# A change to a kernel

A Trainium2 kernel in raw Bass. Each change is traced through the code before it is run; then its result is given, and at the end why.

## The inputs

From the reference program:

~~~python
D_MODEL = 1024
BATCH = 1
SEQ = 256
DEPTH = 2
GRID_W = 64
N_HEADS = 16
N_KV_HEADS = 4
HEAD_DIM = D_MODEL // N_HEADS
GROUP = N_HEADS // N_KV_HEADS
Q_BLOCK = 128
ROPE_THETA = 10000.0
ATTN_QKV = N_HEADS * HEAD_DIM + 2 * N_KV_HEADS * HEAD_DIM
GLA_HEADS = 4
GLA_DK = D_MODEL // 2 // GLA_HEADS
GLA_DV = D_MODEL // GLA_HEADS
GLA_QK = GLA_HEADS * GLA_DK
GLA_V = GLA_HEADS * GLA_DV
GATE_RANK = 16
GATE_TAU = 16.0
GLA_CHUNK = 64
GLA_IN = 2 * GLA_QK + 2 * GLA_V + 2 * GATE_RANK
D_FF = 4 * D_MODEL
N_MIXERS = 2
N_ATTN = (DEPTH + 1) // 2
N_GLA = DEPTH // 2
EPS = 1e-6
N_ATTN_HEADS = 8
ATTN_HEAD_DIM = 64
ATTN_WIDTH = N_ATTN_HEADS * ATTN_HEAD_DIM
MOBA_BLOCK = 256
MOBA_TOPK = 3
Q_CHUNK = 16
CONV_WIDTH = 512
CONV_K = 3
N_BRANCH = 2
SPLIT_SIZES = (ATTN_WIDTH, ATTN_WIDTH, ATTN_WIDTH, CONV_WIDTH, CONV_WIDTH, CONV_WIDTH, D_MODEL, D_MODEL)
IN_COLS = sum(SPLIT_SIZES)
SPLIT_POINTS = tuple(int(s) for s in np.cumsum(SPLIT_SIZES)[:-1])
PEER_HEADS = 8
def setup_inputs(seed=0):
    out = dict(first_inputs(seed))
    for name, value in second_inputs(seed + 1).items():
        if name != "x":
            out[name + "_2"] = value
    return out
def setup_inputs(seed=0):
    import zlib
    import numpy as np
    out = dict(_drawn_inputs(seed))
    spreads = {}
    factors = {'attn_q_norm': 3.731, 'attn_k_norm': 3.43, 'norm2_g_2': 2.878, 'final_g_2': 2.91}
    for name, (base, spread) in spreads.items():
        noise = np.random.default_rng([zlib.crc32(name.encode()), seed]).standard_normal(out[name].shape)
        drawn = base * np.exp(spread * noise) if base else spread * noise
        out[name] = __import__('jax').numpy.asarray(drawn.astype(out[name].dtype))
    for name, factor in factors.items():
        out[name] = (out[name] * factor).astype(out[name].dtype)
    return out
~~~

## The kernel

This version passes the check below. Parts that the changes do not touch are left out, as marked.

~~~python
import math
from contextlib import ExitStack, contextmanager
import numpy as np
import concourse.bass as bass
from concourse import mybir
ALU = mybir.AluOpType
ACT = mybir.ActivationFunctionType
AX = mybir.AxisListType
F32 = mybir.dt.float32
F32R = mybir.dt.float32r
U32 = mybir.dt.uint32
P = 128
D = 1024
S = 256
T = S // P
# ... lines 16 to 18 left out
SLOTS = 4
# ... lines 20 to 23 left out
QK_HEADS = N_HEADS + N_KV
GLA_H, GLA_DK, GLA_DV, CHUNK, RANK = 4, 128, 256, 64, 16
# ... lines 26 to 31 left out
PH, NKEYS, DKEY, TOPK = 8, 128, 128, 16
EXPERTS = NKEYS * NKEYS
STAGE_SEMS = 150
# ... lines 35 to 37 left out
SHIFT1, SCALE1, GATE1, SHIFT2, SCALE2, GATE2 = range(6)
# ... lines 39 to 59 left out
class Stage:
    def __init__(self, nc, K, mem, name):
        K.stages += 1
        self.nc, self.K, self.mem, self.name, self.used = nc, K, mem, f"{name}{K.stages}", 0
    def sb(self, name, shape, dt=F32):
        return self.mem.enter_context(self.nc.sbuf_tensor(f"{self.name}_{name}", shape, dt))
    def ps(self, name, shape, dt=F32):
        return self.mem.enter_context(self.nc.psum_tensor(f"{self.name}_{name}", shape, dt))
    def sem(self, name):
        self.used += 1
        return self.mem.enter_context(self.nc.semaphore(f"{self.name}_{name}", num=STAGE_SEMS + self.used - 1))
    def pool_sem(self, name):
        self.K.pool_sems += 1
        return self.mem.enter_context(self.nc.semaphore(f"{self.name}_{name}",
# ... lines 74 to 84 left out
def ring_view(K, slot, k=KC):
    return K.ring[:, slot, :].rearrange("p (k n) -> p k n", k=k)
def begin_ring(nc, K):
    K.loaded = K.used = 0
    nc.all_engine_barrier(sems_to_clear=range(K.ring_in[0].num, K.ada_out.num + 1))
def start_panels(dma, K, panels, split_done=None, first=None):
    for src, k in panels:
        before = K.loaded - SLOTS
# ... lines 93 to 96 left out
        dma.dma_start(ring_view(K, K.loaded % SLOTS, k), src).then_inc(K.ring_in[K.loaded % SLOTS], 16)
# ... lines 98 to 110 left out
    pe.matmul(out, at(lhs.hi), to(rhs.hi), start=start, stop=False, **more)
    pe.matmul(out, at(lhs.hi), to(rhs.lo), start=False, stop=False, **more)
    return pe.matmul(out, at(lhs.lo), to(rhs.hi), start=False, stop=stop, **more)
def setup(nc, K, A, first_panels):
    with stage(nc, K, "setup") as st:
        rows = st.sb("rows", [KC, P])
        cols = st.ps("cols", [P, HALF])
        loaded, made, turned, gpsimd_own = map(st.sem, ("loaded", "made", "turned", "gpsimd_own"))
        with nc.Block(no_gpsimd_drain=True) as block:
# ... lines 120 to 135 left out
            def _(pe):
                pe.wait_ge(loaded, 16 * 2)
                pe.wait_ge(made, 1)
                pe.transpose(cols[:, 0:KC], rows[:], K.ident[0:KC, 0:KC]).then_inc(turned, 1)
# ... lines 140 to 143 left out
def row_of(K, layer, n):
    return K.ada_dram[layer, n:n + 1, :].partition_broadcast(P)
class Conditions:
    def __init__(self, st, K, csum, bias, layer):
        self.K, self.csum, self.source, self.layer = K, csum, bias, layer
# ... lines 149 to 153 left out
    def sync_end(self, sp):
        sp.wait_ge(self.added, 1)
        sp.dma_start(self.K.ada_dram[self.layer], self.sum[:]).then_inc(self.K.ada_out, 16)
        sp.wait_ge(self.K.ada_out, 16 * (self.layer + 1))
# ... lines 158 to 173 left out
def norm(nc, K, gain=None, hT=None, out=None, panels=()):
    with stage(nc, K, "norm") as st:
        xn = st.sb("xn", [P, T, D])
        rows = st.sb("rows", [P, D]) if gain is not None else K.mod[:, 0, :]
        ssq, ms, std, rstd = (st.sb(n, [P, T]) for n in ("ssq", "ms", "std", "rstd"))
        tp = st.ps("tp", [P, 2 * T, HALF])
        squares = tp[:].rearrange("p (t b) n -> p t (b n)", t=T)
        squared, ms_done, std_done, scaled, xn_done, turned, hi_done, loaded, stored, dve_own = map(
            st.sem, ("squared", "ms_done", "std_done", "scaled", "xn_done", "turned", "hi_done", "loaded",
# ... lines 183 to 185 left out
        with nc.Block(no_gpsimd_drain=True) as block:
            @block.sync
            def _(sp):
                if gain is not None:
                    sp.dma_start(rows[:], gain.partition_broadcast(P)).then_inc(loaded, 16)
                start_panels(sp, K, panels)
                if out is not None:
                    for t in range(T):
                        sp.wait_ge(xn_done, 2 * t + 2)
                        sp.dma_start(out[0][t * P:(t + 1) * P, :], xn[:, t, :]).then_inc(stored, 16)
                    sp.wait_ge(stored, 16 * T)
            @block.scalar
            def _(act):
                act.activation(squares[:, 1, :], K.x[:, 1, :], ACT.Square, accum_out=ssq[:, 1:2]).then_inc(squared, 1)
                act.wait_ge(ms_done, 1)
                act.activation(std[:], ms[:], ACT.Sqrt).then_inc(std_done, 1)
# ... lines 202 to 205 left out
            def _(dve):
# ... lines 207 to 215 left out
                for t in range(T):
                    for f in (0, HALF):
                        dve.scalar_tensor_tensor(
                            out=xn[:, t, f:f + HALF], in0=K.x[:, t, f:f + HALF], scalar=rstd[:, t:t + 1],
                            in1=rows[:, f:f + HALF], op0=ALU.mult,
                            op1=ALU.mult).then_inc(xn_done if gain is not None else scaled, 1)
                    for f in (0, HALF) if gain is None else ():
                        dve.wait_ge(scaled, 2 * t + f // HALF + 1)
                        dve.tensor_tensor(xn[:, t, f:f + HALF], xn[:, t, f:f + HALF], K.mod[:, 1, f:f + HALF],
                                          ALU.add).then_inc(xn_done, 1)
# ... lines 226 to 229 left out
            def _(pe):
                for n in range(2 * T if hT else 0):
                    t, h = n // 2, n % 2
                    pe.wait_ge(xn_done, n + 1)
# ... lines 234 to 237 left out
def between_blocks(nc, K, A, hT, csum):
    with stage(nc, K, "bridge") as st:
        xn = st.sb("xn", [P, T, D])
        rows, scale = (st.sb(n, [P, D]) for n in ("rows", "scale"))
        ssq, ms, std, rstd = (st.sb(n, [P, 2, T]) for n in ("ssq", "ms", "std", "rstd"))
# ... lines 243 to 245 left out
        (squared, ms_done, std_done, x_done, scaled, xn_done, turned, hi_done, rows_in, mod_in, dve_own) = map(
            st.sem, ("squared", "ms_done", "std_done", "x_done", "scaled", "xn_done", "turned", "hi_done",
# ... lines 248 to 250 left out
        with nc.Block(no_gpsimd_drain=True) as block:
            @block.sync
            def _(sp):
                sp.dma_start(rows[:], A.final_norm.rearrange("(a n) -> a n", a=1).partition_broadcast(P)
                             ).then_inc(rows_in, 16)
                sp.wait_ge(K.ada_out, 16)
                sp.dma_start(K.mod[:, 0, :], A.norm1_g_2[0:1, :].partition_broadcast(P)).then_inc(mod_in, 16)
                sp.dma_start(scale[:], row_of(K, 0, SCALE1)).then_inc(mod_in, 16)
                sp.dma_start(K.mod[:, 1, :], row_of(K, 0, SHIFT1)).then_inc(mod_in, 16)
# ... lines 260 to 262 left out
            def _(act):
# ... lines 264 to 266 left out
                act.activation(std[:, 0, :], ms[:, 0, :], ACT.Sqrt).then_inc(std_done, 1)
                for t in range(T):
                    act.wait_ge(x_done, t + 1)
# ... lines 270 to 272 left out
                act.activation(std[:, 1, :], ms[:, 1, :], ACT.Sqrt).then_inc(std_done, 1)
# ... lines 274 to 277 left out
            def _(dve):
# ... lines 279 to 286 left out
                for t in range(T):
                    dve.scalar_tensor_tensor(out=K.x[:, t, :], in0=K.x[:, t, :], scalar=rstd[:, 0, t:t + 1],
                                             in1=rows[:], op0=ALU.mult, op1=ALU.mult).then_inc(x_done, 1)
                dve.wait_ge(mod_in, 16 * 3)
# ... lines 291 to 296 left out
                dve.wait_ge(x_done, T)
                for t in range(T):
                    for f in (0, HALF):
                        dve.scalar_tensor_tensor(
                            out=xn[:, t, f:f + HALF], in0=K.x[:, t, f:f + HALF], scalar=rstd[:, 1, t:t + 1],
                            in1=K.mod[:, 0, f:f + HALF], op0=ALU.mult, op1=ALU.mult).then_inc(scaled, 1)
                    for f in (0, HALF):
                        dve.wait_ge(scaled, 2 * t + f // HALF + 1)
                        dve.tensor_tensor(xn[:, t, f:f + HALF], xn[:, t, f:f + HALF], K.mod[:, 1, f:f + HALF],
                                          ALU.add).then_inc(xn_done, 1)
# ... lines 307 to 312 left out
            def _(pe):
                side.tensor(pe)
                for n in range(2 * T):
                    t, h = n // 2, n % 2
                    pe.wait_ge(xn_done, n + 1)
# ... lines 318 to 321 left out
def split_piece(act, K, w, i, c, piece, piece_free, hi_done):
    if c == 0:
        act.wait_ge(K.ring_in[i % SLOTS], arrived(i))
# ... lines 325 to 334 left out
def project(nc, K, lhs, kinds, evacuate, own_panels=(), following=()):
    panels = take_panels(K, len(kinds))
# ... lines 337 to 388 left out
def rope(nc, K, qkv, qT, kT, A, side_of):
    QK = QK_HEADS * HD
    with stage(nc, K, "rope") as st:
# ... lines 392 to 398 left out
        ms, std, rstd = (st.sb(n, [P, T, QK_HEADS]) for n in ("ms", "std", "rstd"))
        tp = st.ps("tp", [P, 6, HALF])
        loaded, squared, ms_done, std_done, rotated, turned, moved, dve_own = map(
            st.sem, ("loaded", "squared", "ms_done", "std_done", "rotated", "turned", "moved", "dve_own"))
        with nc.Block(no_gpsimd_drain=True) as block:
            @block.sync
            def _(sp):
                sp.dma_start(gains[:, 0, :], A.attn_q_norm[0:1, :].partition_broadcast(P)).then_inc(loaded, 16)
                sp.dma_start(gains[:, 1, :], A.attn_k_norm[0:1, :].partition_broadcast(P)).then_inc(loaded, 16)
# ... lines 408 to 412 left out
            def _(act):
                for t in range(T):
                    act.activation(squares[:, t, :], qkv[:, t, 0:QK], ACT.Square).then_inc(squared, 1)
                for t in range(T):
                    act.wait_ge(ms_done, t + 1)
                    act.activation(std[:, t, :], ms[:, t, :], ACT.Sqrt).then_inc(std_done, 1)
# ... lines 419 to 474 left out
def attend(nc, K, heads, scale, q_of, k_of, v_of, oT):
    B = 3
    with stage(nc, K, "attend") as st:
# ... lines 478 to 483 left out
        scored, shift_done, exp_done, normed, turned, moved, pv_done, o_hi, o_moved, dve_own = map(
            st.sem, ("scored", "shift_done", "exp_done", "normed", "turned", "moved",
                     "pv_done", "o_hi", "o_moved", "dve_own"))
        with nc.Block(no_gpsimd_drain=True) as block:
            @block.tensor
            def _(pe):
# ... lines 490 to 496 left out
                def transposes(h):
# ... lines 498 to 500 left out
                    for t in range(T):
                        for k in range(T):
                            mm = pe.transpose(turn[:, h % 2, k, t * P:(t + 1) * P],
                                              probs[:, h % B, t, k * P:(k + 1) * P], K.ident[:])
# ... lines 505 to 577 left out
def mlp(nc, K, hT, w_in, w_out, conditions, following=()):
    PAIRS = D_FF // HALF
# ... lines 580 to 582 left out
    panels = take_panels(K, 2 * PAIRS)
    slot_in, slot_out = ([(panels[0] + 2 * g + o) % SLOTS for g in range(2)] for o in range(2))
    at_in, at_out = ([arrived(panels[0] + 2 * g + o) for g in range(2)] for o in range(2))
    assert K.loaded == panels[0] + SLOTS
    K.loaded = panels[0] + 2 * PAIRS
# ... lines 588 to 590 left out
    with stage(nc, K, "mlp") as st:
# ... lines 592 to 612 left out
        with nc.Block(no_gpsimd_drain=True) as block:
# ... lines 614 to 627 left out
            def _(pool):
                def load(n, slot):
                    src = w_ada.rearrange("(a k p) n -> p a k n", a=2, p=P)[:, slot, :, bass.ds(n * HALF, HALF)]
                    pool.dma_start(ada_half[:, slot, :, :], src).then_inc(ada_in[slot], 16)
                for slot in range(2):
                    load(0, slot)
                with pool.Fori(1, HALVES // 2) as j:
                    for slot in range(2):
                        pool.wait_ge(summed, STEPS * (2 * j + (slot - 1)))
                        load(j, slot)
            @block.tensor
            def _(pe):
                for t in range(T):
                    for b in range(2):
                        pe.matmul(acc[:, t, b, :], K.ident[:], K.x[:, t, b * HALF:(b + 1) * HALF],
# ... lines 643 to 700 left out
            def _(dve):
                own = Chain(dve, dve_own)
                with dve.Fori(0, TURNS) as i:
# ... lines 704 to 718 left out
                    def condition(step):
                        half, k = step // STEPS, step % STEPS
                        slot = half % 2
                        if k == 0:
                            dve.wait_ge(ada_in[slot], 48 * i + 16 * (half // 2 + 1))
# ... lines 724 to 726 left out
                        row = slot * STEPS + k
                        if row == 0:
                            ins = dve.tensor_scalar(to, ada_half[:, slot, k, :], ccols[:, 0:1], None, ALU.mult)
                        else:
                            ins = dve.scalar_tensor_tensor(out=to, in0=ada_half[:, slot, k, :],
# ... lines 732 to 752 left out
class Tail:
    def __init__(self, st, K, sums, bank, xn, squares, rows, hT):
        self.K, self.sums, self.bank, self.xn, self.squares, self.rows, self.hT = K, sums, bank, xn, squares, rows, hT
        self.ssq = st.sb("tail_ssq", [P, T, 2])
        self.ms, self.std, self.rstd = (st.sb(f"tail_{n}", [P, T]) for n in ("ms", "std", "rstd"))
        (self.summed, self.added, self.squared, self.ms_done, self.std_done, self.xn_done, self.turned, self.hi_done,
         self.rows_in) = map(st.sem, ("tail_summed", "tail_added", "tail_squared", "tail_ms_done", "tail_std_done",
                                      "tail_xn_done", "tail_turned", "tail_hi_done", "tail_rows_in"))
    def sync(self, sp, gain):
        sp.dma_start(self.rows, gain.partition_broadcast(P)).then_inc(self.rows_in, 16)
# ... lines 763 to 780 left out
    def transposes(self, pe, t):
        for h in range(2):
            pe.wait_ge(self.xn_done, 2 * t + h + 1)
            for k in range(4):
                f = (4 * h + k) * P
                mm = pe.transpose(self.bank(2 * t + h)[:, k * P:(k + 1) * P], self.xn[:, t, f:f + P], self.K.ident[:])
            mm.then_inc(self.turned, 1)
    def scalar(self, act):
# ... lines 789 to 793 left out
        def root(t):
            act.wait_ge(self.ms_done, t + 1)
            act.activation(self.std[:, t:t + 1], self.ms[:, t:t + 1], ACT.Sqrt).then_inc(self.std_done, 1)
# ... lines 797 to 810 left out
    def vector(self, dve, own):
# ... lines 812 to 820 left out
        def scaled(t):
            dve.wait_ge(self.std_done, t + 1)
            own(dve.reciprocal(self.rstd[:, t:t + 1], self.std[:, t:t + 1]))
            if t == 0:
                dve.wait_ge(self.rows_in, 16)
            for f in (0, HALF):
                dve.scalar_tensor_tensor(out=self.xn[:, t, f:f + HALF], in0=self.K.x[:, t, f:f + HALF],
                                         scalar=self.rstd[:, t:t + 1], in1=self.rows[:, f:f + HALF], op0=ALU.mult,
                                         op1=ALU.mult).then_inc(self.xn_done, 1)
# ... lines 830 to 847 left out
def gla(nc, K, A, memory, csum, gain, own_panels, out_panels, following):
    KINDS = ("k", "q", "v", "v", "gate", "gate")
    PANELS = len(KINDS)
# ... lines 851 to 854 left out
    panels = take_panels(K, PANELS + 2)
# ... lines 856 to 858 left out
    with stage(nc, K, "gla") as st:
# ... lines 860 to 863 left out
        which = st.sb("which", [P, 2])
        decay = st.sb("decay", [P, 2, GLA_H, N_CHUNKS])
        out_gain = st.sb("out_gain", [P, GLA_DV])
        ssq, ms, std, rstd = (st.sb(n, [P, GLA_H, T]) for n in ("ssq", "ms", "std", "rstd"))
        sums = st.ps("sums", [P, 2, T, HALF])
        more = st.ps("more", [P, 4, HALF])
        v = K.mod
        q, k = (csum[:, a:a + D].rearrange("p (t n) -> p t n", t=T) for a in (4 * D, 5 * D))
        tail = Tail(st, K, sums, lambda n: more[:, n, :], v, gate, csum[:, 5 * D:6 * D], hT)
        with ExitStack() as early:
            def first(name, shape):
                return early.enter_context(nc.sbuf_tensor(f"{st.name}_{name}", shape, F32))
# ... lines 876 to 913 left out
        def source(p):
            if p < PIECES_IN:
                return panels[p // 4], p % 4
            n, c = chunk_order(p - PIECES_IN)
            return panels[PANELS + n], c
        with nc.Block(no_gpsimd_drain=True) as block:
            @block.sync
            def _(sp):
# ... lines 922 to 928 left out
                sp.dma_start(out_gain[:], A.gla_out_norm[0:1, :].partition_broadcast(P)).then_inc(small_in, 16)
                sp.wait_ge(cond_added, 1)
                sp.dma_start(K.ada_dram[0], cond_sum).then_inc(K.ada_out, 16)
                start_panels(sp, K, own_panels, split_done, panels[0])
# ... lines 933 to 935 left out
                start_panels(sp, K, out_panels, split_done, panels[0])
                start_panels(sp, K, following[0:2], split_done, panels[0])
                sp.wait_ge(split_done, ALL)
                start_panels(sp, K, following[2:4], split_done, panels[0])
# ... lines 940 to 965 left out
            def _(pe):
# ... lines 967 to 1009 left out
                def transposes(m, n):
# ... lines 1011 to 1017 left out
                    for h in range(GLA_H):
                        mm = pe.transpose(turn(n)[:, h * P:(h + 1) * P], grown(n)[m][:, h * P:(h + 1) * P], K.ident[:])
# ... lines 1020 to 1062 left out
                def turn_out(half):
# ... lines 1064 to 1066 left out
                    for t in range(T):
                        pe.wait_ge(ready, 2 * half + t + 1)
                        for j in range(4):
                            f = 4 * half + j
                            mm = pe.transpose(more[:, 2 * half + t, j * P:(j + 1) * P],
                                              o[:, t, f // 2, f % 2 * P:(f % 2 + 1) * P], K.ident[:])
# ... lines 1073 to 1125 left out
            def _(act):
                own = Chain(act, act_own)
                def split(p):
                    i, c = source(p)
                    if c == 0:
                        act.wait_ge(K.ring_in[i % SLOTS], arrived(i))
                    if p >= BUFFERS:
                        act.wait_ge(piece_used, p - BUFFERS + 1)
                    act.activation(w.hi[:, p % BUFFERS, :], K.ring[:, i % SLOTS, c * PIECE:(c + 1) * PIECE],
# ... lines 1135 to 1182 left out
                for p in range(ALL):
# ... lines 1184 to 1186 left out
                    if p == 6:
                        take_out(0)
                        act.wait_ge(K.ada_out, 16)
# ... lines 1190 to 1210 left out
                    if p == 22:
                        act.wait_ge(ms_done, 1)
                        act.activation(std[:], ms[:], ACT.Sqrt).then_inc(std_done, 1)
# ... lines 1214 to 1221 left out
            def _(dve):
                own = Chain(dve, dve_own)
                def lower(p):
                    i, c = source(p)
                    dve.wait_ge(hi_done, p + 1)
                    rest_of(dve, w.lo[:, p % BUFFERS, :], K.ring[:, i % SLOTS, c * PIECE:(c + 1) * PIECE],
# ... lines 1228 to 1302 left out
                for p in range(ALL):
# ... lines 1304 to 1313 left out
                    if p == 22:
# ... lines 1315 to 1318 left out
                        own(dve.reciprocal(rstd[:], std[:]))
# ... lines 1320 to 1328 left out
def residual(nc, K, lhs, hT, gain, following):
    panels = take_panels(K, 2)
    BUFFERS = 4
    with stage(nc, K, "residual") as st:
        w = Parts(st.mem, nc, st.name, [P, BUFFERS, PIECE])
        rows = st.sb("rows", [P, D])
        xn, squares = (st.sb(n, [P, T, D]) for n in ("xn", "squares"))
# ... lines 1336 to 1338 left out
        tail = Tail(st, K, sums, lambda n: tp[:, n, :], xn, squares, rows[:], hT)
        with nc.Block(no_gpsimd_drain=True) as block:
            @block.sync
            def _(sp):
                tail.sync(sp, gain)
                sp.wait_ge(split_done, 8)
                start_panels(sp, K, following, split_done, panels[0])
# ... lines 1346 to 1358 left out
            def _(act):
                for p in range(8):
                    n, c = chunk_order(p)
                    i = panels[n]
                    if c == 0:
                        act.wait_ge(K.ring_in[i % SLOTS], arrived(i))
                    if p >= BUFFERS:
                        act.wait_ge(piece_used, p - BUFFERS + 1)
                    act.activation(w.hi[:, p % BUFFERS, :], K.ring[:, i % SLOTS, c * PIECE:(c + 1) * PIECE],
# ... lines 1368 to 1370 left out
            def _(dve):
                own = Chain(dve, dve_own)
                for p in range(8):
                    n, c = chunk_order(p)
                    dve.wait_ge(hi_done, p + 1)
                    rest_of(dve, w.lo[:, p % BUFFERS, :],
                            K.ring[:, panels[n] % SLOTS, c * PIECE:(c + 1) * PIECE],
                            w.hi[:, p % BUFFERS, :]).then_inc(split_done, 1)
                tail.vector(dve, own)
def block_one(nc, K, A, memory):
# ... lines 1381 to 1383 left out
    def wide(w, panels):
        return [(columns(w, n), KC) for n in panels]
# ... lines 1386 to 1396 left out
    norm(nc, K, gain(0, 0), hT=hT, panels=wide(w_qkv, range(3)) + wide(w_o, range(1)))
    with ExitStack() as mem:
        def sb(name, shape):
            return mem.enter_context(nc.sbuf_tensor(name, shape, F32))
# ... lines 1401 to 1413 left out
        residual(nc, K, hT, hT, gain(1, 0), following=pairs(0, range(1, 2)))
    with nc.sbuf_tensor("csum0", [P, ADA], F32) as csum:
        mlp(nc, K, hT, A.mlp_w_in[0], A.mlp_w_out[0], conditions(0, csum), following=wide(w_gla, (1, 0, 2, 3)))
        norm(nc, K, gain(0, 1), hT=hT)
        gla(nc, K, A, memory, csum, gain(1, 1), own_panels=wide(w_gla, (4, 5)),
            out_panels=wide(A.gla_w_o[0], range(2)), following=pairs(1, range(2)))
    with nc.sbuf_tensor("csum1", [P, ADA], F32) as csum:
        mlp(nc, K, hT, A.mlp_w_in[1], A.mlp_w_out[1], conditions(1, csum), following=wide(A.w_in_2[0], range(SLOTS)))
# ... lines 1422 to 1424 left out
        self.K = K
# ... lines 1426 to 1437 left out
def mix(nc, K, A, l, hT, shared, keysT, own_panels, following):
    kinds = ["q", "k", "v", "b", "c", "h", 0, 1, 2, 3]
    PANELS = len(kinds)
    panels = take_panels(K, PANELS + 2)
# ... lines 1442 to 1446 left out
    with stage(nc, K, "mix") as st:
        turned = {n: st.sb(n, [P, 4, S]) for n in ("q", "k", "b", "c", "h")}
# ... lines 1449 to 1474 left out
        def head_at(slot, after):
            h, r = divmod(slot - FIRST - after, EVERY)
            return h if r == 0 and 0 <= h < MH else None
        def head(a, h):
            return turned[a][h % 2 * HD:h % 2 * HD + HD, h // 2, :]
        def score_of(h):
            return scores[:, h % 2, :].rearrange("p (t n) -> p t n", t=T)
        with nc.Block(no_gpsimd_drain=True) as block:
# ... lines 1483 to 1488 stand in the diff
                start_panels(sp, K, own_panels, split_done, panels[0])
                start_panels(sp, K, following, split_done, panels[0])
            @block.gpsimd
            def _(pool):
                own = Chain(pool, pool_own)
                pool.wait_ge(bank_free, 2 * 6)
                own(pool.tensor_tensor(z[:], turned["c"][:], turned["h"][:], ALU.mult))
                pool.wait_ge(cols_moved, 1)
# ... lines 1497 to 1506 left out
            def _(pe):
# ... lines 1508 to 1517 left out
                def transposes(h):
# ... lines 1519 to 1521 left out
                    for t in range(T):
                        for k in range(T):
                            mm = pe.transpose(turn[:, k, t * P:(t + 1) * P], probs[:, h % 2, t, k * P:(k + 1) * P],
                                              K.ident[:])
# ... lines 1526 to 1537 left out
                def turn_keys(n):
# ... lines 1539 to 1543 left out
                    for m in range(4):
                        mm = pe.transpose(scores[:, n % 2, m * P:(m + 1) * P], keys[:, 4 * n + m, :], K.ident[:])
                    mm.then_inc(keys_turned, 1)
                for slot in range(4 * PANELS):
                    n, c = divmod(slot, 4)
                    if n >= 2 and c == 0:
                        pe.wait_ge(bank_free, 2 * (n - 2) + 2)
                    pe.wait_ge(split_done, slot + 1)
                    a = slot % BUFFERS
# ... lines 1553 to 1567 left out
                    if slot == 0:
                        pe.wait_ge(small_in, 16)
                        pe.transpose(scores[:, 0, 0:12], conv_rows[:], K.ident[0:12, 0:12]).then_inc(cols_done, 1)
                    if slot in (2, 3, 5, 7):
                        turn_keys((2, 3, 5, 7).index(slot))
                    if head_at(slot, 0) is not None:
                        score(head_at(slot, 0))
                    if head_at(slot, 4) is not None:
                        transposes(head_at(slot, 4))
                    if head_at(slot, 6) is not None:
                        weigh(head_at(slot, 6))
# ... lines 1579 to 1599 left out
                for t in range(T):
                    pe.wait_ge(gated, t + 1)
                    for b in range(2):
                        for k in range(4):
                            f = (4 * b + k) * P
                            mm = pe.transpose(sums[:, t, b, k * P:(k + 1) * P], gates[:, 0, t, f:f + P], K.ident[:])
                        mm.then_inc(back, 1)
            @block.scalar
            def _(act):
                def split(p):
                    i, c = panels[p // 4], p % 4
                    if c == 0:
                        act.wait_ge(K.ring_in[i % SLOTS], arrived(i))
                    if p >= BUFFERS:
                        act.wait_ge(piece_used, p - BUFFERS + 1)
                    act.activation(w.hi[:, p % BUFFERS, :], K.ring[:, i % SLOTS, c * PIECE:(c + 1) * PIECE],
# ... lines 1616 to 1677 left out
            def _(dve):
                own = Chain(dve, dve_own)
                def lower(p):
                    i, c = panels[p // 4], p % 4
                    dve.wait_ge(hi_done, p + 1)
                    rest_of(dve, w.lo[:, p % BUFFERS, :], K.ring[:, i % SLOTS, c * PIECE:(c + 1) * PIECE],
# ... lines 1684 to 1730 left out
def experts(nc, K, A, l, shared, keysT, following=()):
    VS = 8
# ... lines 1733 to 1737 left out
    out_panels, panels = take_panels(K, 2), take_panels(K, SLOTS)
    queries = [(A.w_query_2[l][:, n * HALF:(n + 1) * HALF].rearrange("(k p) n -> p k n", p=P), KC) for n in (2, 3)]
    steps = [(c, t) for t in range(T) for c in range(4)] + [(c, None) for c in range(4, 2 * PH)]
    with stage(nc, K, "experts") as st:
        yT = shared[:].rearrange("p r n -> p (r n)").rearrange("p (k n) -> p k n", k=KC)
        u_first = st.sb("u_first", [P, 2, D])
        xn = st.sb("xn", [P, T, D])
        h2T = st.sb("h2T", [P, KC, S])
        scores = st.sb("scores", [P, T, PH, 2 * NKEYS])
        v_slot = st.sb("v_slot", [P, VS, D])
# ... lines 1748 to 1762 left out
        ssq, base, std, rstd = (st.sb(n, [P, 2 * T]) for n in ("ssq", "base", "std", "rstd"))
        diagonal = [st.sb(f"diagonal{n}", [P, TOPK, P]) for n in range(2)]
        factor1, scale2 = v_slot[:, 6, :], v_slot[:, 7, :]
        factor2, scaled = xn[:, 0, :], xn[:, 1, :]
# ... lines 1767 to 1784 left out
        v_in = [st.pool_sem(f"v_in{j}") for j in range(VS)]
        (factor_in, mod_in, res_done, x_done, sq_done, base_done, std_done, scaled_x, xn_done, turned, act_moved,
         dve_moved, h2_there) = map(
            st.sem, ("factor_in", "mod_in", "res_done", "x_done", "sq_done", "base_done", "std_done", "scaled_x",
                     "xn_done", "turned", "act_moved", "dve_moved", "h2_there"))
        (q_done, q_moved, scored, scores_moved, at_ready, shift_done, e_done, dots_done, gelu_done, weight_done,
         diagonal_ready, v_used, v_by_dve, factor2_in, next_in, act_own, dve_own) = map(
            st.sem, ("q_done", "q_moved", "scored", "scores_moved", "at_ready", "shift_done", "e_done", "dots_done",
                     "gelu_done", "weight_done", "diagonal_ready", "v_used", "v_by_dve", "factor2_in", "next_in",
                     "act_own", "dve_own"))
        def u_row(n, j):
            if j < 4:
# ... lines 1797 to 1803 stand in the diff
        def v_arrived(n, j):
            return 16 * (n * TOPK // VS + j // VS + 1)
        with nc.Block() as block:
            @block.sync
# ... lines 1808 to 1822 stand in the diff
                                 ).then_inc(next_in, 16)
                    sp.dma_start(K.mod[:, 1, :], row_of(K, l + 1, SHIFT1)).then_inc(next_in, 16)
                    sp.wait_ge(at_ready, UNITS)
                    sp.dma_start(scale1, row_of(K, l + 1, SCALE1)).then_inc(next_in, 16)
                    sp.wait_ge(dots_done, UNITS * TOPK)
                    sp.wait_ge(v_in[TOPK % VS - 1], v_arrived(LAST, TOPK - 1))
                    start_panels(sp, K, following)
            @block.gpsimd
            def _(pool):
                def gather_u(n, j):
                    pool.indirect_dma_start(
                        u_row(n, j), None, rows_u,
                        bass.IndirectOffsetOnAxis(ap=at[:, n, j:j + 1], axis=0)).then_inc(u_in[j], 16)
                def gather_v(n, j):
                    pool.indirect_dma_start(
                        v_slot[:, j % VS, :], None, rows_v,
                        bass.IndirectOffsetOnAxis(ap=at[:, n, j:j + 1], axis=0)).then_inc(v_in[j % VS], 16)
                pool.wait_ge(at_ready, 1)
# ... lines 1841 to 1862 stand in the diff
                    pool.wait_ge(v_used, j - VS + 1)
                    gather_v(0, j)
                pool.wait_ge(q_done, 16)
                for j in range(12, TOPK):
                    gather_u(1, j)
                for n in range(1, UNITS):
                    if n < LAST:
                        pool.wait_ge(at_ready, n + 2)
                    for j in range(TOPK):
                        if n == LAST and j - VS in BY_DVE:
                            pool.wait_ge(v_by_dve, BY_DVE.index(j - VS) + 1)
                        else:
                            before = j + 1 - VS
# ... lines 1876 to 1878 left out
                        gather_v(n, j)
                        if n < LAST:
                            pool.wait_ge(dots_done, TOPK * n + j + 1)
                            gather_u(n + 1, j)
            @block.vector
            def _(dve):
                own = Chain(dve, dve_own)
                def add(t, n):
                    dve.wait_ge(res_done, 2 * t + n + 1)
                    f = slice(n * HALF, (n + 1) * HALF)
                    own(dve.tensor_tensor(xn[:, t, f], made[t][:, n, :], factor1[:, f], ALU.mult))
                    dve.tensor_tensor(K.x[:, t, f], K.x[:, t, f], xn[:, t, f], ALU.add).then_inc(x_done, 1)
                def normalise(t):
# ... lines 1892 to 1897 left out
                    own(dve.reciprocal(rstd[:, t:t + 1], std[:, t:t + 1]))
                    dve.wait_ge(x_done, 2 * t + 2)
                    for f in (0, HALF):
                        dve.scalar_tensor_tensor(
                            out=xn[:, t, f:f + HALF], in0=K.x[:, t, f:f + HALF], scalar=rstd[:, t:t + 1],
                            in1=K.mod[:, 0, f:f + HALF], op0=ALU.mult, op1=ALU.mult).then_inc(scaled_x, 1)
                    for f in (0, HALF):
                        dve.wait_ge(scaled_x, 1 + 2 * t + f // HALF + 1)
                        dve.tensor_tensor(xn[:, t, f:f + HALF], xn[:, t, f:f + HALF], K.mod[:, 1, f:f + HALF],
                                          ALU.add).then_inc(xn_done, 1)
# ... lines 1908 to 1954 left out
                def unit(n):
                    for j in range(TOPK):
                        dve.wait_ge(u_in[j], 16 * n + 16)
                        dve.tensor_tensor_reduce(u_row(n, j), u_row(n, j), h2_ps[n // PH], 1.0, 0.0, ALU.mult,
                                                 ALU.add, dots[:, n, j:j + 1]).then_inc(dots_done, 1)
                    dve.wait_ge(e_done, n + 1)
                    own(dve.reciprocal(inverse[:, n:n + 1], total[:, n:n + 1]))
                    own(dve.tensor_scalar(e[:, n, :], e[:, n, :], inverse[:, n:n + 1], None, ALU.mult))
                    dve.wait_ge(gelu_done, n + 1)
                    dve.tensor_tensor(weight[:, n, :], dots[:, n, :], e[:, n, :], ALU.mult).then_inc(weight_done, 1)
# ... lines 1965 to 1971 stand in the diff
                dve.wait_ge(factor_in, 16)
                normalise(0)
                dve.wait_ge(scores_moved, 2)
                choose(0, both=False)
                normalise(1)
                dve.wait_ge(scores_moved, 4)
                choose(1, both=False)
                dve.wait_ge(h2_there, T)
# ... lines 1980 to 1991 left out
                dve.wait_ge(dots_done, UNITS * TOPK)
                dve.wait_ge(weight_done, UNITS)
                if following:
                    dve.wait_ge(next_in, 16 * 3)
                    own(dve.scalar_tensor_tensor(out=K.mod[:, 0, :], in0=scale1, scalar=1.0, in1=K.mod[:, 0, :],
                                                 op0=ALU.add, op1=ALU.mult))
                for i, j in enumerate(BY_DVE):
                    dve.wait_ge(v_in[j % VS], v_arrived(n, j))
                    if i == 0:
                        dve.tensor_scalar(also, v_slot[:, j % VS, :], weight[:, n, j:j + 1], None,
                                          ALU.mult).then_inc(v_by_dve, 1)
                    else:
                        dve.wait_ge(v_by_dve, i)
                        dve.scalar_tensor_tensor(out=also, in0=v_slot[:, j % VS, :], scalar=weight[:, n, j:j + 1],
# ... lines 2006 to 2011 left out
            def _(act):
                own = Chain(act, act_own)
                def square(t, n):
                    act.wait_ge(x_done, 2 * t + n + 1)
# ... lines 2016 to 2018 left out
                def spread(t):
                    act.wait_ge(base_done, t + 1)
                    act.activation(std[:, t:t + 1], ssq[:, 2 * t + 1:2 * t + 2], ACT.Sqrt, scale=1.0 / D,
# ... lines 2022 to 2026 left out
                def copy_h2(t):
                    act.wait_ge(act_moved, t + 1)
                    act.wait_ge(dve_moved, t + 1)
                    act.activation(h2_ps[t], xn[:, t, :], ACT.Copy).then_inc(h2_there, 1)
# ... lines 2031 to 2051 left out
                                   accum_out=total[:, n:n + 1]).then_inc(e_done, 1)
                def weights(n):
                    act.wait_ge(dots_done, TOPK * n + TOPK)
                    act.activation(dots[:, n, :], dots[:, n, :], ACT.Gelu_apprx_tanh).then_inc(gelu_done, 1)
                    act.wait_ge(weight_done, n + 1)
                    if n >= 2:
                        act.wait_ge(v_used, TOPK * (n - 1))
                    for j in range(TOPK):
                        if n == LAST and j in BY_DVE:
# ... lines 2061 to 2066 stand in the diff
                take_turned(0)
                move_queries(0)
                move_queries(1)
                move_scores(0)
                move_scores(1)
                copy_h2(0)
                move_queries(2)
                move_queries(3)
# ... lines 2075 to 2116 left out
            def _(pe):
                def residual(t, n, some):
                    if t == 0 and some.start == 0:
                        i = out_panels[n]
                        pe.wait_ge(K.ring_in[i % SLOTS], arrived(i))
                    for k in some:
                        mm = pe.matmul(made[t][:, n, :], yT[:, k, t * P:(t + 1) * P],
                                       ring_view(K, out_panels[n] % SLOTS)[:, k, :], start=k == 0, stop=k == KC - 1)
                    if some.stop == KC:
                        mm.then_inc(res_done, 1)
                def transposes(t, n):
                    pe.wait_ge(xn_done, 2 * t + n + 1)
                    for k in range(4):
                        f = (4 * n + k) * P
                        mm = pe.transpose(turn[t][:, n, k * P:(k + 1) * P], xn[:, t, f:f + P], K.ident[:])
                    mm.then_inc(turned, 1)
                def project_step(s):
                    c, t = steps[s]
                    if c % 4 == 0:
                        pe.wait_ge(K.ring_in[panels[c // 4] % SLOTS], arrived(panels[c // 4]))
# ... lines 2137 to 2141 left out
                    for k in range(KC):
                        mm = pe.matmul(apart(s)[:, 0, cut(t)],
                                       chunk_of(K, panels[c // 4], c % 4)[:, k, :], h2T[:, k, cut(t)],
# ... lines 2145 to 2156 left out
                def rows(n, some):
                    for j in some:
# ... lines 2159 to 2161 left out
                        pe.wait_ge(v_in[j % VS], v_arrived(n, j))
                        for b in range(2):
                            mm = pe.matmul(y[n // PH][:, b, :], diagonal[n % 2][:, j, :],
                                           v_slot[:, j % VS, b * HALF:(b + 1) * HALF],
# ... lines 2166 to 2212 left out
class Layer:
    def __init__(self, nc, l):
        self.outer, self.inner = ExitStack(), ExitStack()
        self.keysT = self.outer.enter_context(nc.sbuf_tensor(f"keysT{l}", [P, 2 * PH, P], F32))
        self.shared = self.outer.enter_context(nc.sbuf_tensor(f"shared{l}", [P, 2, D], F32))
        self.hT = Parts(self.inner, nc, f"mix{l}_hT", [P, KC, S])
def block_two(nc, K, A, memory):
    def wide(w, panels):
        return [(columns(w, n), KC) for n in panels]
    for l in range(LAYERS):
# ... lines 2223 to 2226 left out
        with memory.inner:
            if l:
                norm(nc, K, hT=hT, panels=wide(w_in, range(2, SLOTS)))
            mix(nc, K, A, l, hT, memory.shared, keysT, own_panels=wide(w_in, range(SLOTS, 10)),
# ... lines 2231 to 2235 left out
def program(nc, A, out):
    K = Kept()
    K.stages = K.pool_sems = 0
    K.ada_dram = nc.dram_tensor("ada_rows", (LAYERS, 6, D), F32, kind="Internal").ap()
    with ExitStack() as kept:
        def sb(name, shape, dt=F32):
            return kept.enter_context(nc.sbuf_tensor(name, shape, dt))
        K.ring = sb("ring", [P, SLOTS, PANEL])
        K.x = sb("x", [P, T, D])
        K.mod = sb("mod", [P, 2, D])
        K.ident = sb("ident", [P, P])
        K.pick = sb("pick", [P, 6, 6])
        K.c_cols = sb("c_cols", [P, KC])
        K.far = sb("far", [P, T, S])
# ... lines 2250 to 2255 stand in the diff
        block_two(nc, K, A, memory)
        norm(nc, K, A.final_g_2.rearrange("(a n) -> a n", a=1), out=out)
_INS = ["x", "norm_mix", "norm_mlp", "attn_w_qkv", "attn_q_norm", "attn_k_norm", "attn_w_o", "gla_w_in",
        "gla_w_gate_up", "gla_b_gate", "gla_out_norm", "gla_w_o", "mlp_w_in", "mlp_w_out", "final_norm",
        "c_2", "norm1_g_2", "norm2_g_2", "w_ada_2", "b_ada_2", "w_in_2", "conv_w_2", "w_attn_proj_2",
        "w_conv_proj_2", "w_out_2", "w_query_2", "sub_keys_2", "expert_u_2", "expert_v_2", "final_g_2"]
def rope_table():
    half = HD // 2
# ... lines 2264 to 2275 left out
    A = Kept()
# ... lines 2277 to 2287 left out
~~~

## The check

Each version is built for the chip and then run in the instruction-level simulator with its race detector on. The run must end, and the outputs must be finite and agree with the reference within bounds. A version can fail by a data race, a semaphore race, a deadlock, NaN or inf, wrong values, a read of memory that it has not written, or a refusal by the build. The simulator fills memory that was never written with NaN and refuses most reads of bytes that still belong to an earlier tile.

## Change 1, to the kernel above

~~~diff
--- before.py
+++ after.py
@@ -1483,6 +1483,9 @@
             @block.sync
             def _(sp):
                 sp.dma_start(conv_rows[:], conv_w).then_inc(small_in, 16)
+                sp.dma_start(K.mod[:, 0, :], A.norm2_g_2[l:l + 1, :].partition_broadcast(P)).then_inc(K.mod_in, 16)
+                sp.wait_ge(K.ada_out, 16 * (l + 1))
+                sp.dma_start(K.mod[:, 1, :], row_of(K, l, SHIFT2)).then_inc(K.mod_in, 16)
                 for n in range(2):
                     some = slice(n * PH, (n + 1) * PH)
                     sp.dma_start(keys[:, some, :], sub_keys[:, some, :]).then_inc(K.keys_in, 16)
@@ -1797,7 +1800,9 @@
                 return (u_first, shared)[j // 2][:, j % 2, :]
             if n == 0 and j < 8:
                 return diagonal[j // 2 - 2][:, j % 2 * KC:(j % 2 + 1) * KC, :].rearrange("p a b -> p (a b)")
-            slot = panels[j // 4 - (2 if n == 0 else 1)] % SLOTS
+            if n == 0 and j >= 12:
+                return (xn, K.mod)[j // 2 - 6][:, j % 2, :]
+            slot = panels[0 if n == 0 else j // 4 - 1] % SLOTS
             return K.ring[:, slot, j % 4 * D:(j % 4 + 1) * D]
         def by_pe(rows):
             return rows - len([j for j in BY_DVE if j < rows])
@@ -1808,15 +1813,11 @@
             def _(sp):
                 sp.wait_ge(K.ada_out, 16 * (l + 1))
                 sp.dma_start(factor1, row_of(K, l, GATE1)).then_inc(factor_in, 16)
-                sp.dma_start(K.mod[:, 0, :], A.norm2_g_2[l:l + 1, :].partition_broadcast(P)).then_inc(mod_in, 16)
                 sp.dma_start(scale2, row_of(K, l, SCALE2)).then_inc(mod_in, 16)
-                sp.dma_start(K.mod[:, 1, :], row_of(K, l, SHIFT2)).then_inc(mod_in, 16)
                 for n in range(2):
                     sp.wait_ge(res_done, 3 + n)
                     start_panels(sp, K, queries[n:n + 1])
-                sp.wait_ge(h2_there, 1)
-                sp.wait_ge(xn_done, 2 * T)
-                sp.wait_ge(turned, 2)
+                sp.wait_ge(dots_done, TOPK)
                 sp.dma_start(factor2, row_of(K, l, GATE2)).then_inc(factor2_in, 16)
                 if following:
                     sp.dma_start(K.mod[:, 0, :], A.norm1_g_2[l + 1:l + 2, :].partition_broadcast(P)
@@ -1841,22 +1842,25 @@
                 pool.wait_ge(res_done, 2 * T)
                 for j in range(8):
                     gather_u(0, j)
-                for j in range(VS):
-                    if j == 6:
-                        pool.wait_ge(x_done, 2 * T)
-                        pool.wait_ge(scaled_x, 1)
+                for j in range(6):
                     gather_v(0, j)
+                pool.wait_ge(h2_there, T)
+                pool.wait_ge(xn_done, 2 * T)
+                for j in range(12, TOPK):
+                    gather_u(0, j)
                 pool.wait_ge(q_done, 8)
                 for j in range(8, 12):
                     gather_u(0, j)
+                for j in range(6, VS):
+                    gather_v(0, j)
                 pool.wait_ge(at_ready, 2)
                 for j in range(4):
                     pool.wait_ge(dots_done, j + 1)
                     gather_u(1, j)
                 pool.wait_ge(q_done, 12)
-                for j in range(12, TOPK):
-                    gather_u(0, j)
-                for j in range(4, 12):
+                for j in range(8, 12):
+                    gather_u(1, j)
+                for j in range(4, 8):
                     pool.wait_ge(dots_done, j + 4 + 1)
                     gather_u(1, j)
                 for j in range(VS, TOPK):
@@ -1965,7 +1969,8 @@
                 def give_x(t, sums_of):
                     own(dve.tensor_tensor(scaled, sums_of, factor2, ALU.mult))
                     own(dve.tensor_tensor(K.x[:, t, :], K.x[:, t, :], scaled, ALU.add))
-                dve.wait_ge(mod_in, 16 * 3)
+                dve.wait_ge(K.mod_in, 32 * (l + 1))
+                dve.wait_ge(mod_in, 16)
                 dve.scalar_tensor_tensor(out=K.mod[:, 0, :], in0=scale2, scalar=1.0, in1=K.mod[:, 0, :],
                                          op0=ALU.add, op1=ALU.mult).then_inc(scaled_x, 1)
                 dve.wait_ge(scaled_x, 1)
@@ -2061,6 +2066,7 @@
                             continue
                         act.activation(diagonal[n % 2][:, j, :], K.ident[:], ACT.Copy,
                                        scale=weight[:, n, j:j + 1]).then_inc(diagonal_ready, 1)
+                act.activation(std[:, T:T + 1], K.ident[:, 0:1], ACT.Sqrt)
                 square(0, 0)
                 square(0, 1)
                 spread(0)
@@ -2250,6 +2256,7 @@
         K.places = sb("places", [P, TOPK])
         K.ring_in = [kept.enter_context(nc.semaphore(f"ring_in{n}")) for n in range(SLOTS)]
         K.keys_in = kept.enter_context(nc.semaphore("keys_in"))
+        K.mod_in = kept.enter_context(nc.semaphore("mod_in"))
         K.ada_out = kept.enter_context(nc.semaphore("ada_out"))
         memory = Layer(nc, 0)
         block_one(nc, K, A, memory)
~~~

### Trace

**Step 1. The diff, hunk by hunk.**
- mix, sync: adds the loads of `K.mod[:, 0, :]` (norm2 gain) and `K.mod[:, 1, :]` (SHIFT2), both on `K.mod_in`, with a wait on `K.ada_out`.
- `u_row`: unit 0 rows 12..15 move from the ring slot of `panels[1]` to `xn` (12, 13) and `K.mod` (14, 15).
- experts, sync: drops the two `K.mod` loads; the `factor2` load now waits `dots_done >= TOPK`.
- experts, gpsimd: reorders the gathers of u and v; unit 1 rows 8..11 lose their `dots_done` waits.
- DVE: waits `K.mod_in` at 32(l+1) and `mod_in` at 16.
- ACT: adds one Sqrt into `std[:, T:T+1]`.
- program: adds the semaphore `K.mod_in`.

**Step 2. Are the moved `K.mod` loads ordered?**
The last earlier users are the bridge (l = 0) and `norm` (l = 1), each in its own earlier block. `sp.wait_ge(K.ada_out, 16 * (l + 1))` asks for 16, then 32. `gla` posts layer 0's rows, and `sync_end` of the mlp before the bridge posts layer 1's, so the waits can be met. Whether `mix` uses `K.mod` as scratch lies in left-out lines; no printed line of `mix` does. Two DMAs add 32 per layer and the consumer asks for 32, then 64, which is the whole count. `mod_in` now carries only `scale2`, 16, and the wait is 16. The new semaphore is created between `keys_in` and `ada_out`, within the range that `begin_ring` clears if numbers run in order.

**Step 3. Unit 0 rows 12..15.**
j = 12 gives `(xn, K.mod)[0][:, 0, :]`, 13 gives `xn[:, 1, :]`, 14 and 15 give `K.mod[:, 0, :]` and `K.mod[:, 1, :]`, each [P, D] as the gather needs. Could the gather overwrite values still in use? Pool waits `h2_there >= T` and `xn_done >= 2 * T`. The value 4 of `xn_done` comes from the last add of `normalise(1)`, after every read of both `K.mod` rows. `copy_h2(t)` reads `xn[:, t, :]` and posts `h2_there` on completion, so both ACT reads are over; it waits `act_moved` and `dve_moved`, by their names the copies out of the transposes, though those lines are left out. DVE itself waits `h2_there` T before its units, so this wait needs no gather.

**Step 4. Later writers of `xn` and `K.mod`.**
`factor2` is `xn[:, 0, :]`. Sync loads it after `dots_done >= 16`, when rows 12 to 15 of unit 0 have been multiplied. The next layer's gain and SHIFT1 loads into `K.mod` follow that same wait on sync. `scaled` is `xn[:, 1, :]`, written by DVE in `give_x`; `unit(0)` waits `gelu_done`, which ACT posts after `dots_done` 16, so the reduce writing that row has completed. No overlap is open here.

**Step 5. v rows 6 and 7.**
`v_slot[:, 6, :]` is `factor1` and `v_slot[:, 7, :]` is `scale2`. The removed waits were `x_done` 4 and `scaled_x` 1. The gathers now come after `xn_done >= 4`; `normalise(1)` has `dve.wait_ge(x_done, 2 * t + 2)`, so 4 was seen, and DVE's `dve.wait_ge(scaled_x, 1)` came earlier still. Both are covered through DVE.

**Step 6. Ring slots.**
Rows (0, 8..11) lie in `panels[0]`, gathered after `q_done` 8: the eight steps c = 0..3 for two t. Rows (1, 4..7) share those places at j % 4 = 0..3 and wait `dots_done` j + 5 = 9..12, exactly when rows (0, 8..11) are finished. Rows (1, 8..11) lie in `panels[1]`, free after `q_done` 12, and unit 0 no longer uses that slot. The bytes are therefore safe.

**Step 7. Are the semaphores of rows (1, 8..11) safe as well?**
`gather_u(n, j)` posts `u_in[j]` for every unit. DVE waits `dve.wait_ge(u_in[j], 16 * n + 16)`, so unit 0 row 8 waits `u_in[8] >= 16`. Pool's new order is:
- `gather_u(0, 8)` after `q_done` 8, adding 16 to `u_in[8]`;
- `gather_v(0, 6)`, `gather_v(0, 7)`;
- `at_ready` 2, then `gather_u(1, 0..3)` behind `dots_done` 1..4;
- `q_done` 12, then `gather_u(1, 8)`, adding 16 more to `u_in[8]`.

The strongest dots wait before the second increment is `dots_done >= 4`. Row 8 of unit 0 is finished only at `dots_done` 9. So both gathers on `u_in[8]` may be in flight while DVE still sits before its wait for 16. The Trainium skill's page on DMA says 16 engines each post +1 independently, that two DMAs in flight sharing a semaphore let the wait pass before the first has fully landed, and that DMAs through one queue are not ordered. Ten increments of the first gather and six of the second meet 16, with six engines' shares of row (0, 8) missing. Rows 9, 10 and 11 have the same shape.

**Step 8. Does another wait order them after all?**
Could `q_done` 12 imply `dots_done` 9? In the passing version `pool.wait_ge(q_done, 12)` stood before `gather_u(0, 12..15)`, and `unit(0)` needs those rows to reach 16 dots. Had `q_done` 12 depended on the end of `unit(0)`, or on ACT's `weights(0)`, which waits 16, that version would have hung. DVE's loop over j has no other work inside. The same reasoning covers `at_ready` 2. A PE wait on a middle value of `dots_done` is not printed anywhere. Previously the rows (1, 8..11) waited `dots_done` 13..16, which put `u_in[8..11]` behind the wait for unit 0; that is the wait the new order removes.

**Step 9. Other gathers that share a semaphore.**
`gather_u(1, 0..3)` waits j + 1, after its own unit 0 wait. `gather_u(1, 4..7)` waits 9..12, beyond 5..8. `gather_u(1, 12..15)` follows `pool.wait_ge(v_used, j - VS + 1)`, and v rows are used only after weights that need 16 dots. Only rows 8..11 are exposed.

**Step 10. The rest.**
The new Sqrt reads `K.ident[:, 0:1]` and writes column 2 of `std`, [P, 4], all SBUF and legal for ACT. Any later writer of that column would be in left-out lines; DVE's printed reads are `std[:, t:t + 1]`, t = 0, 1. No cycle appears: the unit 0 gathers are all issued before Pool waits on any `dots_done`.

**Step 11. Weighing.**
The fault to expect is the shared count on `u_in[8..11]`: the wait for 16 can be met by increments of two different gathers. It exists by lack of order, whatever the timing, and is met in layer 0's unit 0. Stale data in a row would be only its consequence on some schedules. The forecast is a semaphore race.

Verdict before the run: it fails with a semaphore race (chance of passing: 8 in 100).

### Result

The version failed with a semaphore race.

~~~text
SemaphoreRace: Pool (I-6071) increments semaphore 212:experts13_u_in8 from 16 to 32 and is not ordered after DVE (I-8165)'s wait for it >= 16, which can be met by Pool (I-6035) (incremented it to 16) and also by this update: on hardware the wait may pass after either.
~~~

## Trying a fix

Step 7 found this: semaphore 212, `experts13_u_in8`, is `u_in[8]`; Pool I-6035 and I-6071 are `gather_u(0, 8)` and `gather_u(1, 8)`, DVE I-8165 the unit 0 wait. Each second gather on `u_in[8..11]` must follow its row's `dots_done`, 9 to 12, which comes after that wait.

~~~diff
--- before.py
+++ after.py
@@ -1860,4 +1860,5 @@
                 pool.wait_ge(q_done, 12)
                 for j in range(8, 12):
+                    pool.wait_ge(dots_done, j + 1)
                     gather_u(1, j)
                 for j in range(4, 8):
~~~

DVE posts `dots_done` 9 to 12 only after its waits on `u_in[8..11]`, so each second increment is ordered behind the wait it could have met. The new waits need only unit 0 rows up to 11, all of whose gathers Pool has already issued, so no cycle is added, and no buffer or total changes. A second fault may still show in left-out lines, such as the column of `std` that the new Sqrt writes. That risk is small. Chance of passing: 88 in 100.

The patched version passed the check.

The run confirms that the four waits close the race; the patched version was not run on a chip. It cures the fault: each second increment now follows the wait that it could have met. The cause's "must follow its row's `dots_done`" is too strong: a Pool wait for the first gather's own count of 16 would also do. Issuing rows (1, 8..11) before `dots_done` 9 is given up, though their waits of 9 to 12 are still lower than the 13 to 16 before the change; rows (1, 4..7) behind them now start after `dots_done` 12.

## Why change 1 failed

A wait for a count is safe from a later increment that is ordered after the wait, or after the increments that it counted. The message applies this rule, and the Trainium skill's DMA page gives the ground for it. Before the change, `pool.wait_ge(dots_done, j + 4 + 1)` in `for j in range(4, 12)` guarded the semaphores along with the old buffers. A chip could read a partly landed row (not run), so more than the checker objects.

The trace in hindsight. The forecast was right. Steps 7 and 8 decided it, and step 8 recounted the removed waits correctly. One sentence is too wide: step 10's "the unit 0 gathers are all issued before Pool waits on any `dots_done`" holds for the u gathers alone, since `gather_v(0, j)` for j in `range(VS, TOPK)` comes after those waits. Unit 0's dots wait only on u rows, and the patched version ended, so the finding of no cycle stands. Step 2's "`sync_end` of the mlp before the bridge posts layer 1's" is a guess: the calls of `sync_end` are left out, and the bridge's own `side.tensor(pe)` makes the bridge the likelier place. Steps 3 and 10 also leaned on left-out lines (the copies behind `act_moved`, any later writer of that column of `std`), as they said; step 8 inferred PE's freedom from the passing version's order. The message confirms row 8; rows 9 to 11 have the same order in the code, but no run tested them alone. The patched version's pass indicates that the moved `K.mod` loads and new row places satisfy the check together; neither was tested by itself.

To carry over. When a gather is moved to a freed buffer and its wait is dropped, check separately that the next increment of the same DMA semaphore is ordered after the wait for the earlier one, or after the earlier increments themselves.
